# A change to a kernel

A Trainium2 kernel in raw Bass. Each change is traced through the code before it is run; then its result is given, and at the end why.

## The inputs

From the reference program:

~~~python
D_MODEL = 1024
BATCH = 1
SEQ = 1024
DEPTH = 1
HEAD_DIM_A = 128
KV_HEADS_A = 4
DILATED_GROUPS = ((128, 1), (512, 4), (2048, 16))
N_GROUPS_A = len(DILATED_GROUPS)
Q_HEADS_A = KV_HEADS_A * N_GROUPS_A
ROPE_THETA = 10000.0
GLA_HEADS = 4
GLA_DK = D_MODEL // 2 // GLA_HEADS
GLA_DV = D_MODEL // GLA_HEADS
GLA_LOWRANK = 16
GLA_GATE_TEMP = 16.0
GLA_CHUNK = 64
D_FF = -(-8 * D_MODEL // (3 * 256)) * 256
EPS = 1e-6
W_QA = Q_HEADS_A * HEAD_DIM_A
W_KA = KV_HEADS_A * HEAD_DIM_A
W_VA = KV_HEADS_A * HEAD_DIM_A
W_QB = GLA_HEADS * GLA_DK
W_KB = GLA_HEADS * GLA_DK
W_VB = GLA_HEADS * GLA_DV
W_RB = GLA_HEADS * GLA_DV
IN_SPLITS = (W_QA, W_KA, W_VA, W_QB, W_KB, W_VB, W_RB, GLA_LOWRANK, D_MODEL, D_MODEL)
D_IN = sum(IN_SPLITS)
D_OUT_A = W_VA
D_OUT_B = W_VB
kernel_name = "hybrid_dilated_attn_gla_swiglu"
_drawn_inputs = setup_inputs
def setup_inputs(seed: int = 0) -> dict:
    key = jax.random.key(seed)
    ks = jax.random.split(key, 20)
    f32 = jnp.float32
    def nrm(k, shape, scale):
        return jax.random.normal(k, shape, f32) * scale
    L = DEPTH
    return {
        "x": jax.random.normal(ks[0], (BATCH, SEQ, D_MODEL), f32),
        "positions": jax.random.randint(ks[1], (BATCH, 1), 0, 4096, dtype=jnp.int32)
                     + jnp.arange(SEQ, dtype=jnp.int32)[None, :],
        "norm1": 1.0 + nrm(ks[2], (L, D_MODEL), 0.05),
        "w_in": nrm(ks[3], (L, D_MODEL, D_IN), D_MODEL ** -0.5),
        "qn_a": 1.0 + nrm(ks[4], (L, HEAD_DIM_A), 0.05),
        "kn_a": 1.0 + nrm(ks[5], (L, HEAD_DIM_A), 0.05),
        "w_a_up": nrm(ks[6], (L, GLA_LOWRANK, W_KB), GLA_LOWRANK ** -0.5),
        "b_a": nrm(ks[7], (L, W_KB), 0.1),
        "gn_b": 1.0 + nrm(ks[8], (L, GLA_DV), 0.05),
        "w_proj_a": nrm(ks[9], (L, D_OUT_A, D_MODEL), D_OUT_A ** -0.5),
        "w_proj_b": nrm(ks[10], (L, D_OUT_B, D_MODEL), D_OUT_B ** -0.5),
        "w_out": nrm(ks[11], (L, D_MODEL, D_MODEL), 0.5 * D_MODEL ** -0.5),
        "norm2": 1.0 + nrm(ks[12], (L, D_MODEL), 0.05),
        "w_ffn_gate": nrm(ks[13], (L, D_MODEL, D_FF), D_MODEL ** -0.5),
        "w_ffn_up": nrm(ks[14], (L, D_MODEL, D_FF), D_MODEL ** -0.5),
        "w_ffn_down": nrm(ks[15], (L, D_FF, D_MODEL), 0.5 * D_FF ** -0.5),
    }
def setup_inputs(seed=0):
    import zlib
    import numpy as np
    out = dict(_drawn_inputs(seed))
    spreads = {}
    factors = {'norm1': 3.051,
     'qn_a': 8.0,
     'kn_a': 8.0,
     'w_a_up': 3.306,
     'b_a': 7.563,
     'gn_b': 7.083,
     'norm2': 2.828}
    for name, (base, spread) in spreads.items():
        noise = np.random.default_rng([zlib.crc32(name.encode()), seed]).standard_normal(out[name].shape)
        drawn = base * np.exp(spread * noise) if base else spread * noise
        out[name] = __import__('jax').numpy.asarray(drawn.astype(out[name].dtype))
    for name, factor in factors.items():
        out[name] = (out[name] * factor).astype(out[name].dtype)
    return out
~~~

## The kernel

This version passes the check below. Parts that the changes do not touch are left out, as marked.

~~~python
from contextlib import ExitStack
import concourse.bass as bass
from concourse import mybir
F32 = mybir.dt.float32
F32R = mybir.dt.float32r
I32 = mybir.dt.int32
ALU = mybir.AluOpType
ACT = mybir.ActivationFunctionType
AX = mybir.AxisListType
P = 128
HALF = 512
NEG = -1.0e30
# ... lines 13 to 18 left out
def decoder_layer(nc, x_d, pos_d, norm1_d, w_in_d, qn_d, kn_d, w_up_d, b_a_d, gn_d, w_pa_d, w_pb_d,
                  w_out_d, norm2_d, w_fg_d, w_fu_d, w_fd_d, inv_freq_d, out_d):
    S, D = x_d.shape[1], x_d.shape[2]
    NT = S // P
    NK = D // P
    FF = w_fg_d.shape[2]
    LR = w_up_d.shape[1]
    H = 4
    NG = 3
    DV = gn_d.shape[1]
    W_Q, W_KV, W_B = NG * H * P, H * P, H * P
    C_K = W_Q
    C_V = C_K + W_KV
    C_QB = C_V + W_KV
    C_KB = C_QB + W_B
    C_VB = C_KB + W_B
    C_RB = C_VB + H * DV
    C_AB = C_RB + H * DV
    C_G = C_AB + LR
    SCALE = float(P) ** -0.5
    EPS = 1e-6
    TEMP = 16.0
    assert S == 1024 and D == 1024 and DV == 256 and C_G + 2 * D == w_in_d.shape[2]
    TA, TB, TC = 9, 6, 6
    A0, B0, C0 = 0, H * TA, H * (TA + TB)
    NC_IT = D // (2 * P)
    D0 = C0 + NC_IT * TC
    ND_IT = FF // (2 * P)
    NU = NG * 8
    NB = NU // 2
    LV = 8
    w_in = w_in_d[0].rearrange("(kt p) n -> p kt n", p=P)
# ... lines 51 to 71 left out
    act_hi = sb("act_hi", [P, NK, S], F32R)
    act_lo = sb("act_lo", [P, NK, S], F32R)
# ... lines 74 to 78 left out
    gain1, gain2 = small[:, 0:8], small[:, 8:16]
    ssq, var, rstd = small[:, 16:24], small[:, 24:32], small[:, 32:40]
# ... lines 81 to 117 left out
    with ExitStack() as mem:
        sb = on(mem)
        hold = sb("hold", [P, NT * 64 * 2 + 4 * P + P])
        xin = sb("xin", [P, NT, D])
        junk = sb("junk", [P, D])
# ... lines 123 to 129 left out
        ab_raw = sb("ab_raw", [P, NK, LR])
        ab_w = sb("ab_w", [P, NK, 2 * LR], F32R)
# ... lines 132 to 162 left out
    with ExitStack() as mem:
        sb = on(mem)
        xk = sb("xk", [P, NT, D])
# ... lines 166 to 174 left out
    with ExitStack() as mem:
        sb = on(mem)
        hold2 = sb("hold2", [P, to_tail + 4 * S])
        xn = sb("xn", [P, NT, D])
    bank = [ctx.enter_context(nc.psum_tensor(f"bank{i}", [P, HALF], F32)) for i in range(5)]
    lvl_ps = ctx.enter_context(nc.psum_tensor("lvl_ps", [P, 2, HALF], F32))
    bank7 = ctx.enter_context(nc.psum_tensor("bank7", [P, HALF], F32))
    banks = [*(b[:, :] for b in bank), lvl_ps[:, 0, :], lvl_ps[:, 1, :], bank7[:, :]]
    s_ps, pt_ps, o_ps = banks[2], banks[3], banks[4]
    score_ps = [banks[2], banks[7]]
    x_ps = [banks[5], banks[6]]
    ok_ps = banks[7]
    bank3 = banks[3]
# ... lines 188 to 190 left out
    x_in = [sem(f"x_in{i}") for i in range(NT)]
# ... lines 192 to 197 left out
    ssq_done, var_done, rstd_done, xn_done = sem("ssq_done"), sem("var_done"), sem("rstd_done"), sem("xn_done")
    nt_ready, nt_hi, nt_lo = sem("nt_ready"), sem("nt_hi"), sem("nt_lo")
    ab_hi_done, ab_lo_done = sem("ab_hi_done"), sem("ab_lo_done")
    ab_ready, ab_done = sem("ab_ready"), sem("ab_done")
    ab_in = sem("ab_in")
# ... lines 203 to 205 left out
    t1_ready, t1_sq, t1_ss, t1_var, t1_rstd = (sem("t1_" + n) for n in ("ready", "sq", "ss", "var", "rstd"))
# ... lines 207 to 212 left out
    wgt_out, wb_in, wb_mul, wb_sum, oa_out = (sem(n) for n in ("wgt_out", "wb_in", "wb_mul", "wb_sum", "oa_out"))
# ... lines 214 to 228 left out
    mix_ready, mix_step, y_done, yhi_done, ylo_done = (sem(n) for n in
                                                       ("mix_ready", "mix_step", "y_done", "yhi_done", "ylo_done"))
    down_ready, acc_done = sem("down_ready"), sem("acc_done")
# ... lines 232 to 234 left out
        eng.wait_ge(phase_end, 4 * k)
    def alone(eng):
        eng.sem_inc(passed, 1)
    def leave_phase(eng):
# ... lines 239 to 245 stand in the diff
              8: ["v3", "m0", "l4"], 9: ["t0", "m1", "l5"], 10: ["t1", "m2", "l6"], 11: ["t2", "m3", "l7"]}
    TAIL_B = {0: ["t3", "m4"], 1: ["t4", "m5"], 2: ["t5", "m6"], 3: ["t6", "m7"], 4: ["t7"]}
    def jobs_b(s, h, tail):
        own = [(j[0], int(j[1:]), h) for j in JOBS_B.get(s, [])]
        old = [(j[0], int(j[1:]), h - 1) for j in TAIL_B.get(s, [])] if tail else []
        return old + own if s == 4 else own + old
    def rest_ps(c):
        return banks[4] if c % 2 else banks[7]
# ... lines 254 to 264 left out
            r, b = n // 2, n % 2
            return t[:, 4 * P * b + r:4 * P * b + r + 4 * P - 3:4]
        return t[:, n:n + 8 * P - 7:8]
    @block.sync
# ... lines 269 to 275 stand in the diff
                dst = dst.rearrange("p (kt n) -> p kt n", n=P)
            sp.dma_start(dst, src).then_inc(raw_in[slot_of(k)], 16)
        def free(n):
            sp.wait_ge(lo_done, n - 2)
            alone(sp)
        def load_a(h, k):
            cols = [C_V + P * h, C_K + P * h, P * h, W_KV + P * h, 2 * W_KV + P * h,
                    C_G + 4 * P * h, C_G + 4 * P * h + P, C_G + 4 * P * h + 2 * P, C_G + 4 * P * h + 3 * P]
            load(A0 + TA * h + k, k, w_in[:, :, bass.ds(cols[k], P)])
# ... lines 285 to 289 left out
        with sp.Fori(1, H) as h:
# ... lines 291 to 293 left out
        with sp.Fori(0, H) as h:
            cols = [C_KB + P * h, C_QB + P * h, C_VB + DV * h, C_VB + DV * h + P,
                    C_RB + DV * h, C_RB + DV * h + P]
            for k in range(TB):
                free(B0 + TB * h + k)
                load(B0 + TB * h + k, k, w_in[:, :, bass.ds(cols[k], P)])
        def load_c(i, k):
            free(C0 + TC * i + k)
# ... lines 302 to 308 left out
        def load_output(i):
            src = oa_d[i] if i < H else ob_d[i - H]
            alone(sp)
            sp.dma_start(stage[:, i % 4, :], src).then_inc(stage_in[i % 4], 16)
        load_c(0, 0)
        load_c(0, 1)
        sp.wait_ge(f_done, 36 * H)
        sp.wait_ge(el_done, 4 * H)
        sp.wait_ge(vb_ready, 4 * H)
        sp.wait_ge(oa_out, 16 * H)
# ... lines 319 to 321 left out
        sp.wait_ge(ob_out, 16 * (H - 1))
        for i in range(4, N_ST):
            sp.wait_ge(stage_lo, i - 3)
            load_output(i)
        for k in range(3, TC):
            load_c(0, k)
        with sp.Fori(1, NC_IT) as i:
            for k in range(TC):
# ... lines 330 to 340 left out
        for tt in range(NT):
            sp.wait_ge(acc_done, 16 * (NC_IT + ND_IT - 1) + 2 * tt + 2)
            sp.dma_start(out_t[:, tt, :], xk[:, tt, :]).then_inc(out_done, 16)
        sp.wait_ge(out_done, 16 * NT)
    @block.gpsimd
    def _(pool):
# ... lines 347 to 356 left out
        def norm_rstd(j, size):
            for i in range(NT // size):
                cols = slice(size * i, size * i + size)
                pool.wait_ge(var_done, NT * j + size * i + size)
                pool.tensor_tensor(rstd[:, cols], var[:, cols], mhalf[:, 0:size],
                                   ALU.pow).then_inc(rstd_done, size)
# ... lines 363 to 380 left out
        for i in range(2):
            pool.dma_start(w_up[LR * i:LR * i + LR, :], w_up_d[0]).then_inc(const_in, 16)
# ... lines 383 to 388 left out
        def pool_rope(h, j):
# ... lines 390 to 396 left out
            pool.tensor_tensor(rs[:, :, 0:64], qg[:, :, 64:128], sin_b, ALU.mult).then_inc(t1_sin, 1)
# ... lines 398 to 415 left out
        def merge_weights(h):
# ... lines 417 to 419 left out
            pool.dma_start(wd.rearrange("g c t -> c g t"), e8[:, :, :]).then_inc(wgt_out, 16)
            pool.wait_ge(wgt_out, 16 * h + 16)
# ... lines 422 to 425 left out
        def merge_sum(h):
            pool.wait_ge(wb_mul, 3 * h + 3)
            pool.tensor_tensor(wb[:, 0, :], wb[:, 0, :], wb[:, 1, :], ALU.add).then_inc(wb_sum, 1)
            pool.wait_ge(wb_sum, 2 * h + 1)
            pool.tensor_tensor(wb[:, 0, :], wb[:, 0, :], wb[:, 2, :], ALU.add).then_inc(wb_sum, 1)
# ... lines 431 to 435 left out
        with pool.Fori(1, H) as h:
# ... lines 437 to 464 left out
        def pool_head(h, tail):
            def pool_d(p):
                for lv in range(8):
# ... lines 468 to 477 left out
                    if lv < 7:
# ... lines 479 to 481 left out
                        pool.tensor_tensor(dv[:, :, 0, :], ref, bv[:, :, 0, :], ALU.subtract).then_inc(d_done, 1)
                        pool.tensor_tensor(dv[:, :, 1, :], bv[:, :, 1, :], ref, ALU.subtract).then_inc(d_done, 1)
                    else:
                        bv = bp.rearrange("p (n m) -> p n m", m=P)
                        dv = dst.rearrange("p (n m) -> p n m", m=P)
                        ref = bv[:, :, P - 1:P].broadcast_to([P, 2, P])
                        pool.tensor_tensor(dv, ref, bv, ALU.subtract).then_inc(d_done, 2)
            last = ["o0", "o1", "o2", "o3"]
# ... lines 490 to 496 stand in the diff
                elif w[0] == "o":
                    pool_o(h, int(w[1]))
                elif w[0] == "O":
# ... lines 500 to 516 left out
        with pool.Fori(1, H) as h:
# ... lines 518 to 523 left out
        def load_gates(i, w):
# ... lines 525 to 528 left out
            pool.dma_start(gl[:, xh, :, :], src[:, :, HALF * xh:HALF * xh + HALF]).then_inc(gl_in[xh], 16)
        load_gates(0, 0)
        load_gates(0, 1)
        for tt in range(NT):
            pool.dma_start(xk[:, tt, :], x_t[:, tt, :]).then_inc(xk_in, 16)
        load_gates(0, 2)
        load_gates(0, 3)
        with pool.Fori(1, NC_IT) as i:
            for w in range(4):
                load_gates(i, w)
        norm_rstd(1, 4)
    @block.scalar
    def _(act):
# ... lines 542 to 574 stand in the diff
        act.activation(sin_t[:, :, :], tra[:, :, :], ACT.Sin).then_inc(sin_done, 1)
        act.wait_ge(pos_step, 16)
        act.activation(cos_t[:, :, :], trb[:, :, :], ACT.Sin).then_inc(sin_done, 1)
        act.preload_act_table_set("natural_log_exp_and_others")
        act.wait_ge(ab_ready, 2)
        act.copy(ab_t[:, 0:HALF], banks[2][0:2 * LR, :]).then_inc(ab_done, 1)
        act.copy(ab_t[:, HALF:S], banks[3][0:2 * LR, :]).then_inc(ab_done, 1)
# ... lines 582 to 587 left out
        def act_head_a(h, behind):
            for s in range(2 * TA):
                k, xh = s // 2, s % 2
                if xh == 0:
                    act.wait_ge(st_ready, 2 * TA * h + 2 * k)
                    hi_tile(k + 2, 3 * h + (k + 2) // 3 + 1)
                act.wait_ge(st_ready, 2 * TA * h + s + 1)
                if k == 0:
                    act.wait_ge(vtr_ready, 6 * h)
                    dst = v_raw[:, HALF * xh:HALF * xh + HALF]
# ... lines 598 to 604 left out
                act.copy(dst, banks[xh]).then_inc(st_evac, 1)
                if k > 4:
                    act.wait_ge(st_evac, 2 * TA * h + s + 1)
                    act.dma_start(gate_d[bass.ds(4 * h + k - 5, 1)].rearrange("a p t -> (a p) t")
                                  [:, HALF * xh:HALF * xh + HALF], gbuf[:, xh, :]).then_inc(gate_out[xh], 16)
                for job in JOBS_A.get(s, []):
                    j = int(job[1:])
                    if job[0] == "v":
                        act.wait_ge(vtr_ready, 6 * h + j + 1)
                        act.wait_ge(pv_ready, NB * h)
                        act.copy(vt[:, 4 * j:4 * j + 4, :],
                                 x_ps[X_ORDER.index(job) % 2].rearrange("p (u d) -> p u d", d=P)
                                 ).then_inc(v_evac, 1)
                    elif job[0] == "a":
                        act.wait_ge(t1_ready, 8 * h + j + 1)
                        act.wait_ge(rot_done, 16 * h + 2 * j)
                        act.activation(rc[:, :, :],
                                       x_ps[X_ORDER.index(job) % 2].rearrange("p (t d) -> p t d", d=P),
                                       ACT.Square).then_inc(t1_sq, 1)
                    elif job[0] == "b":
                        act.wait_ge(t2_ready, 8 * h + j + 1)
                        act.wait_ge(s_ready, NB * h)
                        act.copy(qk_t[:, j // 2, HALF * (j % 2):HALF * (j % 2) + HALF],
                                 x_ps[X_ORDER.index(job) % 2]).then_inc(t2_evac, 1)
                    else:
                        if 2 <= j < NB + 2:
# ... lines 631 to 640 left out
                            act.copy(o, i_).then_inc(pt_evac, 1)
                        if j < NB:
                            act.wait_ge(neg_max, NB * h + j + 1)
                            for i in range(2):
# ... lines 645 to 648 left out
                                act.activation(t, t, ACT.Exp, bias=nmax[:, u:u + 1], scale=SCALE,
                                               accum_out=stats[:, NU + u:NU + u + 1]).then_inc(p_done, 1)
# ... lines 651 to 654 left out
            act.copy(stat_sb[:, :], pt_ps[0:2 * NU, 0:P]).then_inc(stat_sbd, 1)
        act_head_a(0, False)
        with act.Fori(1, H) as h:
            act_head_a(h, True)
        act.wait_ge(gate_out[0], 16 * 2 * NK)
        act.wait_ge(gate_out[1], 16 * 2 * NK)
        leave_phase(act)
        enter_phase(act, 2)
        def act_head(h, tail):
# ... lines 664 to 666 left out
            act.copy(w_up_h[:, :], w_up[:, bass.ds(P * h, P)]).then_inc(up_copied, 1)
            act.copy(b_a_h[:, :], b_a[:, bass.ds(h, 1)]).then_inc(up_copied, 1)
# ... lines 669 to 678 left out
            def act_e(p):
# ... lines 680 to 684 left out
                if tail:
# ... lines 686 to 688 left out
                if tail:
# ... lines 690 to 692 left out
            for s in range(2 * TB):
                k, xh = s // 2, s % 2
                if xh == 0:
                    act.wait_ge(st_ready, base + 2 * k)
                    hi_tile(k + 2, B0 // 3 + 2 * h + (k + 2) // 3 + 1)
                act.wait_ge(st_ready, base + s + 1)
                if k == 0:
                    act.wait_ge(l_ready, 8 * h)
                    act.copy(kf[:, HALF * xh:HALF * xh + HALF], banks[xh]).then_inc(st_evac, 1)
# ... lines 702 to 709 stand in the diff
                        act.wait_ge(vb_ready, 4 * h + (s - 5 if s >= 6 else 0))
                        act.copy(raw2[:, xh, :], banks[xh]).then_inc(st_evac, 1)
                    else:
                        act.wait_ge(ob_gated, 4 * h)
                        act.copy(g_t[:, (s - 8) // 2, HALF * xh:HALF * xh + HALF], banks[xh]).then_inc(st_evac, 1)
                for kind, j, jh in jobs_b(s, h, tail):
                    if kind == "z":
                        act_z(j)
                    elif kind == "v":
# ... lines 719 to 724 stand in the diff
                        act.wait_ge(kh_ready, 8 * h + j + 1)
                        act.wait_ge(kv_ready, 8 * h)
                        act.copy(khat[:, j, :], s_ps[:, P * (j % 4):P * (j % 4) + P]).then_inc(kh_evac, 1)
                    else:
# ... lines 729 to 731 left out
                if tail and s == 2:
                    act_silu(h - 1)
                if not tail and s == 1:
                    act_weights(H - 1)
        E_AFTER = {2: 0, 3: 1, 5: 2, 6: 3}
        def act_silu(h):
            act.wait_ge(st_evac, 2 * B0 + 2 * TB * (h + 1))
            act.activation(g_t[:, :, :], g_t[:, :, :], ACT.Silu).then_inc(g_done, 1)
            act.preload_act_table_set("natural_log_exp_and_others")
        def act_square(h, j, ps):
# ... lines 742 to 744 left out
            act.activation(osq[:, :], ps[:, 0:DV], ACT.Square,
                           accum_out=ost[:, 0, j:j + 1]).then_inc(o_sq, 1)
# ... lines 747 to 754 left out
        def act_t(h, j):
            act.wait_ge(obt_ready, 8 * h + j + 1)
            act.wait_ge(ob_out, 16 * h)
            act.copy(ob_t[:, :, P * j:P * j + P],
                     bank3[:, 0:2 * P].rearrange("p (e t) -> p e t", e=2)).then_inc(obt_evac, 1)
        act_head(0, False)
        with act.Fori(1, H) as h:
            act_head(h, True)
        def split_hi(i):
            if i == 0:
                act.wait_ge(kh_ready, 8 * H)
                act.wait_ge(att_done, 8 * H)
            if i == H:
                act.wait_ge(st_ready, 2 * B0 + 2 * TB * H)
            if i < N_ST:
                act.wait_ge(stage_in[i % 4], 16 * (i // 4 + 1))
                src = stage[:, i % 4, :]
            else:
                act.wait_ge(ob_gated, 4 * (H - 1) + 2 * (i - N_ST) + 2)
                src = ob_t[:, i - N_ST, :]
            dst = oa_hi[:, i, :] if i < H else act_hi[:, i - H, :]
# ... lines 776 to 791 stand in the diff
                elif k < 5:
# ... lines 793 to 799 stand in the diff
            f, xh = w // 2, w % 2
# ... lines 801 to 807 stand in the diff
                        act.wait_ge(gl_in[xh], 16 * (2 * i + k // 2 + 1))
                        act.activation(gl[:, xh, :, :], gl[:, xh, :, :], ACT.Sigmoid).then_inc(sig_done, 1)
# ... lines 810 to 818 stand in the diff
                if k in (0, 2):
                    for xh in range(2):
                        w = k + xh
                        act.wait_ge(mix_ready, 8 * it + 4 * (k // 2) + xh + 1)
                        act.wait_ge(y_done, 4 * it + (w - 1 if w >= 2 else 0))
                        act.activation(gl[:, xh, 0, :], banks[xh], ACT.Silu).then_inc(sig_done, 1)
# ... lines 825 to 831 stand in the diff
    @block.vector
    def _(dve):
        def lo_tile(n, k, width=1024):
# ... lines 835 to 870 stand in the diff
        steps = [0]
        def step(ins):
            steps[0] += 1
# ... lines 874 to 876 left out
        step(dve.tensor_tensor(ang[:, :, :], posf[:, :, None].broadcast_to([P, NT, 64]),
                               invf[:, None, :].broadcast_to([P, NT, 64]), ALU.mult))
        for shift, t in ((0.0, tra), (0.25, trb)):
            tt_ = t[:, :, :]
            step(dve.tensor_scalar(tt_, ang[:, :, :], 1.0 / TWO_PI, shift, ALU.mult, ALU.add))
            step(dve.tensor_scalar(tt_, tt_, ROUND, -ROUND, ALU.add, ALU.add))
            r1 = red[:, :, :]
            step(dve.scalar_tensor_tensor(out=r1, in0=tt_, scalar=-PI_C1, in1=ang[:, :, :],
                                          op0=ALU.mult, op1=ALU.add))
            step(dve.scalar_tensor_tensor(out=r1, in0=tt_, scalar=-PI_C2, in1=r1, op0=ALU.mult, op1=ALU.add))
            step(dve.scalar_tensor_tensor(out=r1, in0=tt_, scalar=-PI_C3, in1=r1, op0=ALU.mult, op1=ALU.add))
            step(dve.tensor_scalar(tt_, r1, shift * TWO_PI, PI_SAFE, ALU.add, ALU.min))
# ... lines 889 to 892 left out
        dve.tensor_scalar(parf[:, :], parj[:, :], NEG, None, ALU.mult).then_inc(par_done, 1)
# ... lines 894 to 910 left out
        def merge_diffs(h):
# ... lines 912 to 916 left out
            dve.wait_ge(wgt_out, 16 * h)
            for g in range(NG):
                dve.tensor_tensor(like(e8[:, g, :], g), order(st8[:, 0, g, :], g), like(mm8[:, :], g),
                                  ALU.subtract).then_inc(c_diff, 1)
        def merge_norm(h):
            for g in range(NG):
                dve.wait_ge(c_exp, 3 * h + g + 1)
                merge_step(dve.tensor_tensor(like(z8[:, g, :], g), order(st8[:, 1, g, :], g), like(e8[:, g, :], g),
                                             ALU.mult), 8 * h + 4 + g)
# ... lines 926 to 928 left out
            for g in range(NG):
                dve.tensor_tensor(e8[:, g, :], e8[:, g, :], z8[:, NG, :], ALU.mult).then_inc(c_wgt, 1)
        def merge_mul(h, g):
            dve.wait_ge(wb_in, 16 * h + 16)
            dve.wait_ge(u_done, NB * h + NB)
            ut = u_t[:, 8 * g:8 * g + 8, :]
            if g == 0:
                w_, u_ = wb[:, 0, :].rearrange("p (u q) -> p u q", u=8), ut
            elif g == 1:
                w_ = wb[:, 1, :].rearrange("p (b j r) -> p b j r", b=2, r=4)
                u_ = ut.rearrange("p (r b) j -> p b j r", b=2)
            else:
                w_ = wb[:, 2, :].rearrange("p (i r) -> p i r", r=8)
                u_ = ut.rearrange("p r i -> p i r")
            dve.tensor_tensor(w_, w_, u_, ALU.mult).then_inc(wb_mul, 1)
        def dve_head_a(h, behind):
            for s in range(2 * TA):
# ... lines 946 to 948 left out
                for job in JOBS_A.get(s, []):
                    j = int(job[1:])
                    if job[0] == "a":
# ... lines 952 to 954 left out
                        dve.tensor_reduce(qk_st[:, 0, j, :], rc[:, :, :], AX.X, ALU.add).then_inc(t1_ss, 1)
                        dve.wait_ge(t1_ss, n + 1)
                        dve.tensor_scalar(qk_st[:, 1, j, :], qk_st[:, 0, j, :], 1.0 / P, EPS,
                                          ALU.mult, ALU.add).then_inc(t1_var, 1)
                        dve.wait_ge(t1_rstd, n + 1)
                        dve.wait_ge(t1_sin, n)
                        gain = k_gain if j < 2 else q_gain
                        for i in range(4):
                            dve.scalar_tensor_tensor(out=qg[:, i, :], in0=ps[:, i, :], scalar=qk_st[:, 2, j, i:i + 1],
                                                     in1=gain[:, :], op0=ALU.mult, op1=ALU.mult).then_inc(t1_gain, 1)
# ... lines 965 to 967 left out
                        dve.tensor_tensor(rc[:, :, :].rearrange("p t (a f) -> p t a f", a=2),
                                          qg[:, :, :].rearrange("p t (a f) -> p t a f", a=2), cb,
                                          ALU.mult).then_inc(t1_cos, 1)
                        dve.tensor_tensor(rs[:, :, 64:128], qg[:, :, 0:64], sin_t[:, 4 * (j % 2):4 * (j % 2) + 4, :],
                                          ALU.mult).then_inc(t1_cos, 1)
# ... lines 973 to 975 left out
                        dve.tensor_tensor(rot[:, j % 2, :, 0:64], rc[:, :, 0:64], rs[:, :, 0:64],
                                          ALU.subtract).then_inc(rot_done, 1)
                        dve.tensor_tensor(rot[:, j % 2, :, 64:128], rc[:, :, 64:128], rs[:, :, 64:128],
                                          ALU.add).then_inc(rot_done, 1)
                    elif job[0] == "s":
                        if j < NB:
# ... lines 982 to 994 left out
                            dve.tensor_scalar(nmax[:, 2 * j:2 * j + 2], stats[:, 2 * j:2 * j + 2], -SCALE, None,
                                              ALU.mult).then_inc(neg_max, 1)
# ... lines 997 to 1014 left out
        def dve_head(h, tail):
            def dve_z(xh):
# ... lines 1017 to 1020 left out
                dve.tensor_scalar(zm[:, :], o_ps, b_a_h[:, 0:1], 0.0, ALU.add, ALU.min).then_inc(z_min, 1)
# ... lines 1022 to 1026 left out
                for c in range(4):
                    cols = slice(HALF * xh + P * c, HALF * xh + P * c + P)
                    dve.tensor_tensor_scan(bcum[:, cols], zm[:, P * c:P * c + P], za[:, P * c:P * c + P], 0.0,
                                           ALU.add, ALU.subtract).then_inc(b_done, 1)
            def dve_f(p):
                cols = slice(2 * P * p, 2 * P * p + 2 * P)
# ... lines 1033 to 1037 left out
                for lv in range(7):
                    m = 64 >> lv
                    dve.wait_ge(e_done, 36 * h + 9 * p + lv + 1)
                    fv, ev, kv, qv = (t.rearrange("p (n two m) -> p n two m", two=2, m=m) for t in
                                      (fbuf[:, p % 2, lv, :], dbuf[:, lv, :], kf[:, cols], qf[:, cols]))
                    dve.tensor_tensor(fv[:, :, 0, :], kv[:, :, 0, :], ev[:, :, 0, :], ALU.mult)
                    dve.tensor_tensor(fv[:, :, 1, :], qv[:, :, 1, :], ev[:, :, 1, :], ALU.mult).then_inc(f_done, 1)
                dve.wait_ge(e_done, 36 * h + 9 * p + 8)
                dve.tensor_tensor(fbuf[:, p % 2, 7, :], kf[:, cols], dbuf[:, 7, :], ALU.mult).then_inc(f_done, 1)
                dve.wait_ge(e_done, 36 * h + 9 * p + 9)
                t = qh[:, cols]
                dve.tensor_tensor(t, qf[:, cols], t, ALU.mult).then_inc(f_done, 1)
            def dve_l(c):
# ... lines 1051 to 1053 left out
                for b in range(2):
                    dve.tensor_tensor(lvm[:, 4 * b:4 * b + 4, :],
                                      lvl_ps[:, b, :].rearrange("p (l t) -> p l t", t=P),
                                      gmask[:, 4 * b:4 * b + 4, :], ALU.mult).then_inc(l_mask, 1)
# ... lines 1058 to 1060 left out
                dve.tensor_reduce(att[:, c, :], lvm[:, :, :].rearrange("p l t -> p t l"), AX.X,
                                  ALU.add).then_inc(att_done, 1)
            for s in range(2 * TB):
                k, xh = s // 2, s % 2
                if xh == 0:
                    lo_tile(B0 + TB * h + k + 2, k + 2)
                for kind, j, jh in jobs_b(s, h, tail):
                    if kind == "z":
                        dve_z(j)
                    elif kind == "l":
                        if not tail and j == 0:
# ... lines 1072 to 1076 left out
                    dve_f(F_AFTER[s])
                if tail and s == 4:
                    dve_gate(h - 1)
                if not tail and s == 0:
# ... lines 1081 to 1088 stand in the diff
            dve.wait_ge(o_sq, n + 1)
            if c == 0:
                dve.tensor_copy(state[:, 1, :], ps[:, DV:2 * DV]).then_inc(state_done, 1)
            else:
                dve.wait_ge(state_done, n)
                dve.wait_ge(el_done, 4 * h + c // 2 + 1)
                dve.scalar_tensor_tensor(out=state[:, (c + 1) % 2, :], in0=state[:, c % 2, :],
                                         scalar=elast[:, c:c + 1], in1=ps[:, DV:2 * DV],
                                         op0=ALU.mult, op1=ALU.add).then_inc(state_done, 1)
            dve.tensor_scalar(ost[:, 1, c:c + 1], ost[:, 0, c:c + 1], 1.0 / DV, EPS,
                              ALU.mult, ALU.add).then_inc(o_var, 1)
        def dve_gate(h):
            dve.wait_ge(g_done, h + 1)
            for j in range(4):
                e, xh = j // 2, j % 2
                dve.wait_ge(obt_evac, 8 * h + 4 * xh + 4)
                t = ob_t[:, e, HALF * xh:HALF * xh + HALF]
                dve.scalar_tensor_tensor(out=t, in0=t, scalar=gn[:, e:e + 1],
                                         in1=g_t[:, e, HALF * xh:HALF * xh + HALF], op0=ALU.mult,
                                         op1=ALU.mult).then_inc(ob_gated, 1)
        dve_head(0, False)
        with dve.Fori(1, H) as h:
            dve_head(h, True)
        def split_lo(i):
            dve.wait_ge(stage_hi, i + 1)
            src = stage[:, i % 4, :] if i < N_ST else ob_t[:, i - N_ST, :]
            hi, lo = (oa_hi[:, i, :], oa_lo[:, i, :]) if i < H else (act_hi[:, i - H, :], act_lo[:, i - H, :])
            dve.tensor_tensor(lo, src, hi.bitcast(F32), ALU.subtract).then_inc(stage_lo, 1)
        for c in range(4, 8):
            dve_m(H - 1, c, rest_ps(c))
            if c > 4:
# ... lines 1120 to 1132 stand in the diff
                        make_y(w)
                        f, xh = w // 2, w % 2
                        dve.wait_ge(yhi_done, 4 * it + w + 1)
                        dve.tensor_tensor(y_lo[:, f, HALF * xh:HALF * xh + HALF], yf[:, xh, :],
                                          y_hi[:, f, HALF * xh:HALF * xh + HALF].bitcast(F32),
                                          ALU.subtract).then_inc(ylo_done, 1)
                if k == 4:
# ... lines 1140 to 1145 stand in the diff
                        if d == 0:
# ... lines 1147 to 1153 stand in the diff
                dve.wait_ge(sig_done, 4 * i + w + 1)
                dve.wait_ge(y_done, 4 * i + w)
                dve.wait_ge(yhi_done, 4 * i + (w - 1 if w >= 2 else 0))
                dve.wait_ge(ylo_done, 4 * i + (w - 1 if w >= 2 else 0))
                dve.tensor_tensor(ya[:, :], banks[xh], gl[:, xh, 0, :], ALU.mult).then_inc(mix_step, 1)
# ... lines 1159 to 1166 stand in the diff
                f, xh = w // 2, w % 2
                dve.wait_ge(mix_ready, 8 * it + 4 * f + xh + 3)
                dve.wait_ge(sig_done, 4 * it + w + 1)
                dve.wait_ge(yhi_done, 4 * it + (w - 1 if w >= 2 else 0))
                dve.wait_ge(ylo_done, 4 * it + (w - 1 if w >= 2 else 0))
                dve.tensor_tensor(yf[:, xh, :], banks[2 + xh], gl[:, xh, 0, :], ALU.mult).then_inc(y_done, 1)
            finish_pair(it, D0 + TC * i, last, swiglu)
        with dve.Fori(0, ND_IT - 1) as i:
# ... lines 1175 to 1177 left out
    def _(pe):
        def three(ps, lhs_hi, lhs_lo, rhs_hi, rhs_lo, first, last):
            pe.matmul(ps, lhs_hi, rhs_hi, start=first, stop=False)
            pe.matmul(ps, lhs_hi, rhs_lo, start=False, stop=False)
            return pe.matmul(ps, lhs_lo, rhs_hi, start=False, stop=last)
        def stream(ps, k, hi, lo, xh, kts=NK, staged=0):
            for kt in range(kts):
                if staged:
                    pe.wait_ge(stage_lo, staged + kt + 1)
                cols = slice(P * kt, P * kt + P)
                t = slice(HALF * xh, HALF * xh + HALF)
                mm = three(ps, w_hi[:, slot_of(k), cols], w_lo[:, slot_of(k), cols],
                           hi[:, kt, t], lo[:, kt, t], kt == 0, kt == kts - 1)
            return mm
        def norm_turn(j, xt):
            for g in range(2 * NK):
                xh, kt = g // NK, g % NK
                pe.wait_ge(xn_done, 8 * j + 4 * xh + 4)
                if j and g == 0:
                    pe.wait_ge(y_done, 4 * NC_IT)
                if j and g == 4:
                    pe.wait_ge(acc_done, 16 * NC_IT)
                if g >= 8:
                    pe.wait_ge(nt_lo, 16 * j + g - 7)
                for i in range(4):
                    tt = 4 * xh + i
                    mm = pe.transpose(banks[g % 8][:, P * i:P * i + P],
                                      xt[:, tt, P * kt:P * kt + P], ident[:, :])
# ... lines 1206 to 1214 stand in the diff
                mm = pe.matmul(banks[2 + xh][0:2 * LR, :], ab_w[:, kt, :], act_lo[:, kt, t], start=False,
                               stop=(kt == NK - 1))
            mm.then_inc(ab_ready, 1)
        leave_phase(pe)
        def pe_head_a(h, behind):
# ... lines 1220 to 1278 left out
            for s in range(2 * TA):
# ... lines 1280 to 1284 left out
                stream(banks[xh], k, act_hi, act_lo, xh).then_inc(st_ready, 1)
# ... lines 1286 to 1321 left out
        def pe_head(h, tail):
# ... lines 1323 to 1344 left out
            def pe_l(c):
                p, cols = c // 2, slice(P * (c % 2), P * (c % 2) + P)
# ... lines 1347 to 1354 left out
                ct = slice(P * c, P * c + P)
# ... lines 1356 to 1358 left out
                pe.transpose(s_ps[:, P * (c % 4):P * (c % 4) + P], fbuf[:, p % 2, 7, cols], ident[:, :]
                             ).then_inc(kh_ready, 1)
            for s in range(2 * TB):
# ... lines 1362 to 1365 left out
                stream(banks[xh], k, act_hi, act_lo, xh).then_inc(st_ready, 1)
                if s in after_a:
                    pe.wait_ge(*after_a[s])
                if not tail and s == 4:
                    pe.wait_ge(t2_evac, 8 * H)
                for kind, j, jh in jobs_b(s, h, tail):
# ... lines 1372 to 1379 left out
        def pe_m(h, c, ps=ok_ps, other=0):
            n = 8 * h + c
            p, cols = c // 2, slice(P * (c % 2), P * (c % 2) + P)
# ... lines 1383 to 1400 left out
        with pe.Fori(1, H) as h:
# ... lines 1402 to 1406 left out
        leave_phase(pe)
        def pair(it, n0, src_a, src_b, kts_a, first=False):
            for k in range(4):
# ... lines 1410 to 1415 stand in the diff
                        stream(banks[xh], k, *src_a, xh, kts_a).then_inc(mix_ready, 1)
                    else:
                        stream(banks[2 + xh], k, *src_b, xh, staged=H if first and k == 1 and xh == 0 else 0
                               ).then_inc(mix_ready, 1)
            pe.wait_ge(lo_done, n0 + TC)
            for d in range(16):
                tt, nh = d // 2, d % 2
                if d % 8 == 0:
                    pe.wait_ge(ylo_done, 4 * it + 3 + d // 8)
                pe.wait_ge(acc_done, 16 * it + (d - 3 if d >= 4 else 0))
                cols = slice(P * tt, P * tt + P)
                for kt in range(2):
                    out = slice(HALF * nh, HALF * nh + HALF)
                    mm = three(banks[4 + d % 4], y_hi[:, kt, cols], y_lo[:, kt, cols],
                               w_hi[:, slot_of(4 + kt), out], w_lo[:, slot_of(4 + kt), out], kt == 0, kt == 1)
                mm.then_inc(down_ready, 1)
        pe.wait_ge(st_evac, 2 * B0 + 2 * TB * H)
        pe.wait_ge(l_mask, 16 * H)
        pe.wait_ge(stage_lo, H)
        pair(0, C0, (oa_hi, oa_lo), (act_hi, act_lo), H, first=True)
# ... lines 1436 to 1442 stand in the diff
_INS = ["x", "positions", "norm1", "w_in", "qn_a", "kn_a", "w_a_up", "b_a", "gn_b", "w_proj_a", "w_proj_b",
        "w_out", "norm2", "w_ffn_gate", "w_ffn_up", "w_ffn_down"]
def kernel(**inputs):
# ... lines 1446 to 1457 left out
~~~

## The check

Each version is built for the chip and then run in the instruction-level simulator with its race detector on. The run must end, and the outputs must be finite and agree with the reference within bounds. A version can fail by a data race, a semaphore race, a deadlock, NaN or inf, wrong values, a read of memory that it has not written, or a refusal by the build. The simulator fills memory that was never written with NaN and refuses most reads of bytes that still belong to an earlier tile. The race detector takes semaphore waits and drains, with what follows from them, as order. Queue order serves between TensorE's matmuls and transposes, except in the row-tile case below; on another engine it does not order a compute instruction's write after an earlier compute instruction's read, whatever the distance. It also counts as data races, when nothing orders them, two engines on one PSUM bank and 32-partition quadrant, reads included; two matmuls from different row tiles of one tiling mode into one bank and quadrant; and two Pool instructions in which different Q7 cores both read or both write the same 16 partitions, the cores being counted from each operand's start partition. A wait on an engine's compute instruction covers its earlier compute instructions. Most reads of SBUF or PSUM bytes last written under another tensor's name are refused, padding included.

## Change 1, to the kernel above

~~~diff
--- before.py
+++ after.py
@@ -239,7 +239,7 @@
         eng.drain().then_inc(phase_end, 1)
     JOBS_A = {2: ["v0", "v1"], 3: ["v2", "a0"], 4: ["v3", "a1"], 5: ["v4", "a2", "b0"],
               6: ["v5", "a3", "b1"], 7: ["a4", "b2"], 8: ["a5", "b3", "s0"], 9: ["a6", "b4", "s1"],
-              10: ["a7", "b5", "s2", "s3"], 11: ["b6", "s4", "s5"], 12: ["b7", "s6"], 13: ["s7", "s8"],
+              10: ["a7", "b5", "s2"], 11: ["b6", "s3", "s4"], 12: ["b7", "s5", "s6"], 13: ["s7", "s8"],
               14: ["s9", "s10"], 15: ["s11"], 16: ["s12", "s13"], 17: ["s14"]}
     X_ORDER = [j for s in sorted(JOBS_A) for j in JOBS_A[s] if j[0] in "vab"]
     JOBS_B = {0: ["z0"], 1: ["z1"], 4: ["l0"], 5: ["v0", "l1"], 6: ["v1", "l2"], 7: ["v2", "l3"],
@@ -269,7 +269,8 @@
     def _(sp):
         for i in range(NT):
             sp.dma_start(xin[:, i, :], x_t[:, i, :]).then_inc(x_in[i], 16)
-        sp.dma_start(ab_raw[:, :, :], w_in[:, :, C_AB:C_AB + LR]).then_inc(ab_in, 16)
+            if i == 3:
+                sp.dma_start(ab_raw[:, :, :], w_in[:, :, C_AB:C_AB + LR]).then_inc(ab_in, 16)
         def load(n, k, src, parts=None):
             dst = w_raw[:, slot_of(k), :] if parts is None else w_raw[:, slot_of(k), 0:parts]
             if len(src.shape) == 3:
@@ -490,7 +491,7 @@
             if tail:
                 work = ["O4", "O5", "d0", "O6", "d1", "O7", "d2", "G0", "d3"] + last
             else:
-                work = ["d0", "W0", "d1", "d2", "S0", "d3"] + last
+                work = ["d0", "W0", "d1", "S0", "d2", "d3"] + last
             for w in work:
                 if w[0] == "d":
                     pool_d(int(w[1]))
@@ -542,33 +543,30 @@
         def hi_tile(k, turn, width=1024):
             act.wait_ge(raw_in[slot_of(k)], 16 * turn)
             act.copy(w_hi[:, slot_of(k), 0:width], w_raw[:, slot_of(k), 0:width]).then_inc(hi_done, 1)
-        def norm_hi(j, xt, gain, jk):
+        def norm_hi(j, gain):
             def square(tt):
-                n = NT * j + tt
-                if j == 0:
-                    act.wait_ge(x_in[tt], 16)
-                    if n:
-                        act.wait_ge(ssq_done, n)
-                else:
-                    act.wait_ge(acc_done, 16 * (NC_IT - 1) + 2 * tt + 2)
-                act.activation(jk(tt), xt[:, tt, :], ACT.Square,
+                act.wait_ge(x_in[tt], 16)
+                if tt:
+                    act.wait_ge(ssq_done, tt)
+                act.activation(junk[:, :], xin[:, tt, :], ACT.Square,
                                accum_out=ssq[:, tt:tt + 1]).then_inc(ssq_done, 1)
-            first = 4 if j == 0 else NT
-            for tt in range(first):
-                square(tt)
+            if j == 0:
+                for tt in range(4):
+                    square(tt)
             for g in range(2 * NK):
                 xh, kt = g // NK, g % NK
-                if g % 2 == 0 and first + g // 2 < NT:
-                    square(first + g // 2)
+                if j == 0 and g % 2 == 0 and g < NK:
+                    square(4 + g // 2)
+                if j == 0 and g == 4:
+                    act.wait_ge(ab_in, 16)
+                    act.copy(ab_w[:, :, 0:LR], ab_raw[:, :, :]).then_inc(ab_hi_done, 1)
                 if g == 0 and j == 0:
                     act.wait_ge(gain_in, 16)
                 act.wait_ge(nt_ready, 16 * j + g + 1)
                 act.activation(act_hi[:, kt, HALF * xh:HALF * xh + HALF], banks[g % 8], ACT.Copy,
                                scale=gain[:, kt:kt + 1]).then_inc(nt_hi, 1)
         act.preload_act_table_set("natural_log_exp_and_others")
-        norm_hi(0, xin, gain1, lambda tt: junk[:, :])
-        act.wait_ge(ab_in, 16)
-        act.copy(ab_w[:, :, 0:LR], ab_raw[:, :, :]).then_inc(ab_hi_done, 1)
+        norm_hi(0, gain1)
         hi_tile(0, 1)
         hi_tile(1, 1)
         act.wait_ge(pos_step, 9)
@@ -702,8 +700,6 @@
                 elif k == 1:
                     act.mul(qf[:, HALF * xh:HALF * xh + HALF], banks[xh], SCALE).then_inc(st_evac, 1)
                 else:
-                    if not tail and s == 4:
-                        act.wait_ge(wgt_out, 16 * H)
                     if not tail and s == 8:
                         act.wait_ge(oa_out, 16 * H)
                     if s < 8:
@@ -719,6 +715,8 @@
                         e, vh = j // 2, j % 2
                         act.wait_ge(vb_ready, 4 * h + j + 1)
                         act.wait_ge(kv_ready, 8 * h)
+                        if not tail and j == 0:
+                            act.wait_ge(wgt_out, 16 * H)
                         act.copy(vtok[:, 4 * vh:4 * vh + 4, P * e:P * e + P],
                                  bank3.rearrange("p (c d) -> p c d", d=P)).then_inc(vb_evac, 1)
                     elif kind == "l":
@@ -776,16 +774,20 @@
             act.copy(dst, src).then_inc(stage_hi, 1)
         for c in range(4, 8):
             act_square(H - 1, c, rest_ps(c))
-            split_hi(2 * (c - 4)) if c < 7 else None
+            if c < 7:
+                split_hi(2 * (c - 4))
             act_normed(H - 1, c, rest_ps(c))
             act_t(H - 1, c - 1)
-            split_hi(2 * (c - 4) + 1) if c < 7 else act_silu(H - 1)
+            if c < 7:
+                split_hi(2 * (c - 4) + 1)
+        act_silu(H - 1)
         act_t(H - 1, 7)
+        hi_tile(2, C0 // 3 + 1)
         for i in range(6, H + 2 * H):
             split_hi(i)
         leave_phase(act)
         enter_phase(act, 3)
-        def pair_loop(i, it0, first, turn0, last, fn):
+        def pair_loop(i, it0, turn0, fn, start=False, end=False):
             for k in range(TC):
                 if k == 0:
                     act.wait_ge(down_ready, 16 * (it0 + i))
@@ -793,7 +795,7 @@
                     act.wait_ge(mix_ready, 8 * (it0 + i) + 2 * k)
                 else:
                     act.wait_ge(down_ready, 16 * (it0 + i) + 16)
-                if not (last and k >= 4):
+                if not (end and k >= 4) and not (start and k == 0):
                     hi_tile(k + 2, turn0 + 2 * i + (k + 2) // 3 + 1)
                 fn(k)
         def hi_y(it, w):
@@ -801,7 +803,7 @@
             act.wait_ge(y_done, 4 * it + w + 1)
             act.wait_ge(down_ready, 16 * it)
             act.copy(y_hi[:, f, HALF * xh:HALF * xh + HALF], yf[:, xh, :]).then_inc(yhi_done, 1)
-        with act.Fori(0, NC_IT) as i:
+        def merge_pair(i, start, end):
             def merge(k):
                 if k in (0, 2):
                     for xh in range(2):
@@ -810,9 +812,17 @@
                 if k in (1, 3):
                     hi_y(i, k - 1)
                     hi_y(i, k)
-            pair_loop(i, 0, C0, C0 // 3, False, merge)
-        act.wait_ge(mix_ready, 8 * NC_IT)
-        norm_hi(1, xk, gain2, lambda tt: xn[:, tt, :])
+                if k == 4 and end:
+                    for tt in range(NT):
+                        act.wait_ge(acc_done, 16 * (NC_IT - 1) + 2 * tt + 2)
+                        act.activation(xn[:, tt, :], xk[:, tt, :], ACT.Square,
+                                       accum_out=ssq[:, tt:tt + 1]).then_inc(ssq_done, 1)
+            pair_loop(i, 0, C0 // 3, merge, start=start)
+        merge_pair(0, True, False)
+        with act.Fori(1, NC_IT - 1) as i:
+            merge_pair(i, False, False)
+        merge_pair(NC_IT - 1, False, True)
+        norm_hi(1, gain2)
         def ffn(i, last):
             it = NC_IT + i
             def silu(k):
@@ -825,7 +835,7 @@
                 if k in (1, 3):
                     hi_y(it, k - 1)
                     hi_y(it, k)
-            pair_loop(i, NC_IT, D0, D0 // 3, last, silu)
+            pair_loop(i, NC_IT, D0 // 3, silu, end=last)
         with act.Fori(0, ND_IT - 1) as i:
             ffn(i, False)
         ffn(ND_IT - 1, True)
@@ -835,36 +845,33 @@
             dve.wait_ge(hi_done, n + 1)
             dve.tensor_tensor(w_lo[:, slot_of(k), 0:width], w_raw[:, slot_of(k), 0:width],
                               w_hi[:, slot_of(k), 0:width].bitcast(F32), ALU.subtract).then_inc(lo_done, 1)
-        def norm_lo(j, xt, xo, gain, size):
-            def variance(i):
-                cols = slice(size * i, size * i + size)
-                dve.wait_ge(ssq_done, NT * j + size * i + size)
-                dve.tensor_scalar(var[:, cols], ssq[:, cols], 1.0 / D, EPS,
-                                  ALU.mult, ALU.add).then_inc(var_done, size)
-            def normed(tt):
-                if size == 1:
-                    variance(tt)
-                dve.wait_ge(rstd_done, NT * j + size * (tt // size) + size)
-                dve.tensor_scalar(xo[:, tt, :], xt[:, tt, :], rstd[:, tt:tt + 1], None,
-                                  ALU.mult).then_inc(xn_done, 1)
-            if size > 1:
-                for i in range(NT // size):
-                    variance(i)
-            for tt in range(4):
-                normed(tt)
-            for g in range(2 * NK):
-                xh, kt = g // NK, g % NK
-                if g % 2 == 0 and g < NK:
-                    normed(4 + g // 2)
-                dve.wait_ge(nt_hi, 16 * j + g + 1)
-                hs = act_hi[:, kt, HALF * xh:HALF * xh + HALF].bitcast(F32)
-                dve.scalar_tensor_tensor(out=act_lo[:, kt, HALF * xh:HALF * xh + HALF], in0=banks[g % 8],
-                                         scalar=gain[:, kt:kt + 1], in1=hs, op0=ALU.mult,
-                                         op1=ALU.subtract).then_inc(nt_lo, 1)
-        norm_lo(0, xin, xin, gain1, 1)
-        dve.wait_ge(ab_hi_done, 1)
-        dve.tensor_tensor(ab_w[:, :, LR:2 * LR], ab_raw[:, :, :], ab_w[:, :, 0:LR].bitcast(F32),
-                          ALU.subtract).then_inc(ab_lo_done, 1)
+        def variance(j, size, i):
+            cols = slice(size * i, size * i + size)
+            dve.wait_ge(ssq_done, NT * j + size * i + size)
+            dve.tensor_scalar(var[:, cols], ssq[:, cols], 1.0 / D, EPS, ALU.mult, ALU.add).then_inc(var_done, size)
+        def normed(j, size, tt):
+            xt, xo = (xk, xn) if j else (xin, xin)
+            dve.wait_ge(rstd_done, NT * j + size * (tt // size) + size)
+            dve.tensor_scalar(xo[:, tt, :], xt[:, tt, :], rstd[:, tt:tt + 1], None, ALU.mult).then_inc(xn_done, 1)
+        def norm_lo(j, g, gain):
+            xh, kt = g // NK, g % NK
+            dve.wait_ge(nt_hi, 16 * j + g + 1)
+            hs = act_hi[:, kt, HALF * xh:HALF * xh + HALF].bitcast(F32)
+            dve.scalar_tensor_tensor(out=act_lo[:, kt, HALF * xh:HALF * xh + HALF], in0=banks[g % 8],
+                                     scalar=gain[:, kt:kt + 1], in1=hs, op0=ALU.mult,
+                                     op1=ALU.subtract).then_inc(nt_lo, 1)
+        for tt in range(4):
+            variance(0, 1, tt)
+            normed(0, 1, tt)
+        for g in range(2 * NK):
+            if g % 2 == 0 and g < NK:
+                variance(0, 1, 4 + g // 2)
+                normed(0, 1, 4 + g // 2)
+            if g == 6:
+                dve.wait_ge(ab_hi_done, 1)
+                dve.tensor_tensor(ab_w[:, :, LR:2 * LR], ab_raw[:, :, :], ab_w[:, :, 0:LR].bitcast(F32),
+                                  ALU.subtract).then_inc(ab_lo_done, 1)
+            norm_lo(0, g, gain1)
         lo_tile(0, 0)
         lo_tile(1, 1)
         dve.wait_ge(pos_in, 16 * 2)
@@ -1081,8 +1088,11 @@
                     merge_diffs(H - 1)
                 if not tail and s == 1:
                     merge_norm(H - 1)
-                if not tail and 4 <= s <= 6:
-                    merge_mul(H - 1, s - 4)
+                if not tail and s == 3:
+                    merge_mul(H - 1, 0)
+                if not tail and s == 4:
+                    merge_mul(H - 1, 1)
+                    merge_mul(H - 1, 2)
         F_AFTER = {2: 0, 3: 1, 5: 2, 7: 3}
         def dve_m(h, c, ps):
             n = 8 * h + c
@@ -1120,13 +1130,14 @@
                 split_lo(2 * (c - 5))
                 split_lo(2 * (c - 5) + 1)
         dve_gate(H - 1)
+        lo_tile(C0 + 2, 2)
         for i in range(6, H + 2 * H):
             split_lo(i)
         leave_phase(dve)
         enter_phase(dve, 3)
-        def finish_pair(it, n0, last, make_y):
+        def finish_pair(it, n0, last, make_y, start=False, beside=None):
             for k in range(TC):
-                if k != 4 and not (last and k == 5):
+                if k != 4 and not (last and k == 5) and not (start and k == 0):
                     lo_tile(n0 + k + 2, k + 2)
                 if k in (1, 3):
                     for w in (k - 1, k):
@@ -1140,6 +1151,8 @@
                     for d in range(16):
                         if d == 4 and not last:
                             lo_tile(n0 + k + 2, k + 2)
+                        if beside:
+                            beside(d)
                         tt, nh = d // 2, d % 2
                         dve.wait_ge(down_ready, 16 * it + d + 1)
                         t = xk[:, tt, HALF * nh:HALF * nh + HALF]
@@ -1147,7 +1160,7 @@
                             dve.wait_ge(acc_done, 16 * it)
                             dve.wait_ge(xk_in, 16 * NT)
                         dve.tensor_tensor(t, banks[4 + d % 4], t, ALU.add).then_inc(acc_done, 1)
-        with dve.Fori(0, NC_IT) as i:
+        def merge_pair(i, start=False, beside=None):
             def merge(w):
                 f, xh = w // 2, w % 2
                 dve.wait_ge(mix_ready, 8 * i + 4 * f + xh + 3)
@@ -1159,8 +1172,21 @@
                 dve.tensor_tensor(yb[:, :], banks[2 + xh], gl[:, xh, 1, :], ALU.mult).then_inc(mix_step, 1)
                 dve.wait_ge(mix_step, 8 * i + 2 * w + 2)
                 dve.tensor_tensor(yf[:, xh, :], ya[:, :], yb[:, :], ALU.add).then_inc(y_done, 1)
-            finish_pair(i, C0 + TC * i, False, merge)
-        norm_lo(1, xk, xn, gain2, 4)
+            finish_pair(i, C0 + TC * i, False, merge, start, beside)
+        def norm2_first(d):
+            if d == 10:
+                variance(1, 4, 0)
+            if 12 <= d:
+                normed(1, 4, d - 12)
+        merge_pair(0, start=True)
+        with dve.Fori(1, NC_IT - 1) as i:
+            merge_pair(i)
+        merge_pair(NC_IT - 1, beside=norm2_first)
+        variance(1, 4, 1)
+        for g in range(2 * NK):
+            if g % 2 == 0 and g < NK:
+                normed(1, 4, 4 + g // 2)
+            norm_lo(1, g, gain2)
         def ffn(i, last):
             it = NC_IT + i
             def swiglu(w):
@@ -1206,9 +1232,9 @@
                 mm.then_inc(nt_ready, 1)
         pe.wait_ge(pool_const, 2)
         norm_turn(0, xin)
-        pe.wait_ge(nt_lo, 16)
         pe.wait_ge(ab_lo_done, 1)
         for xh in range(2):
+            pe.wait_ge(nt_lo, 16 if xh else 11)
             t = slice(HALF * xh, HALF * xh + HALF)
             for kt in range(NK):
                 pe.matmul(banks[2 + xh][0:2 * LR, :], ab_w[:, kt, :], act_hi[:, kt, t], start=(kt == 0), stop=False)
@@ -1410,6 +1436,8 @@
                 f = k // 2
                 pe.wait_ge(lo_done, n0 + k + 1)
                 for xh in range(2):
+                    if kts_a == NK and k == 0 and xh == 1:
+                        pe.wait_ge(nt_lo, 32)
                     w = 2 * f + xh
                     if k % 2 == 0:
                         pe.wait_ge(y_done, 4 * it + (w - 1 if w >= 2 else 0))
@@ -1436,7 +1464,7 @@
         with pe.Fori(1, NC_IT) as i:
             pair(i, C0 + TC * i, (oa_hi, oa_lo), (act_hi, act_lo), H)
         norm_turn(1, xn)
-        pe.wait_ge(nt_lo, 32)
+        pe.wait_ge(nt_lo, 16 + 9)
         with pe.Fori(0, ND_IT) as i:
             pair(NC_IT + i, D0 + TC * i, (act_hi, act_lo), (act_hi, act_lo), NK)
     ctx.close()
~~~

### Trace

1. Hunks, in order.
 - JOBS_A: `s3` moves from slot 10 to 11, `s5` from 11 to 12.
 - SP: the `ab_raw` DMA moves to just after the fourth `xin` load (`ab_in`).
 - Pool: `S0` moves before `d2`.
 - ACT `norm_hi`: squares only for j == 0, `ab_w` high copy at g == 4.
 - ACT: the `wgt_out` wait moves from s == 4 to job v0. `hi_tile(2, C0 // 3 + 1)` is pulled before phase 3.
 - ACT: the merge loop is peeled, with the norm-2 squares at k == 4 of the last pair (`xn`, `ssq`).
 - DVE: `variance`/`normed`/`norm_lo` are split, and the ab low part is at g == 6. `merge_mul` is at s == 3 and 4. `lo_tile(C0 + 2, 2)` is early. `norm2_first` runs inside the last merge pair.
 - PE: `nt_lo` waits become 11/16 and 25/32.

2. JOBS_A. Do PE, ACT and DVE still agree, and are inputs ready? ACT and DVE print loops over the same dictionary. PE's consumer is left out. Score order stays s0..s14. Both moved jobs go later, so s3 and s5 still follow their b jobs; s4 stays in slot 11, after b5 in 10. `X_ORDER` holds only v, a, b and is unchanged. No printed line breaks.

3. ab chain. ACT at g == 4 waits `ab_in` 16, which SP issues after load 3 with no wait. DVE at g == 6 waits `ab_hi_done` 1. ACT's g == 4 copy needs nothing from DVE's g == 6 beyond `ssq_done`, its own, and `nt_ready` for g ≤ 3. PE's g ≤ 7 turns need no `nt_lo`. No cycle.

4. Norm 1. `square(tt)` waits `ssq_done` tt, so `junk` has one writer at a time. `variance(0, 1, tt)` waits `ssq_done` tt+1, so ACT's read of `xin[:, tt]` ends before `normed` overwrites it. Squares 4..7 fall at g = 0, 2, 4, 6, as the old condition gave.

5. PE ab matmuls. With xh = 0 the wait is `nt_lo` 11: g = 0..10 finished. Operands are g = 0..7. Bank 2 was last used by g = 10. With xh = 1 the wait is 16: bank 3's g = 11 and all second-half tiles are finished. DVE and ACT may still read banks 3 to 7 while bank 2 is written; those are different banks.

6. Merge of the last head A. DVE s == 3 runs `merge_mul(H-1, 0)` and waits `wb_in`, from Pool's W0. W0 follows d0, whose bcum is from the z jobs at s = 0, 1, and needs the weights from `merge_norm` at s == 1, whose exponentials ACT makes at s == 1. Pool's S0 then waits `wb_mul` 3h+3 (= 12), finished at DVE s == 4. Does DVE at s ≤ 4 need d2? `F_AFTER` is {2: 0, 3: 1, 5: 2, 7: 3}, so p = 2 is first used at s = 5. `l0` at s = 4 uses p = 0. No cycle.

7. Removed `wgt_out` wait before ACT's `raw2` write at s == 4. Could `raw2` lie over `e8`, which the weights DMA reads? The layout is left out. Other order: `E_AFTER = {2: 0, 3: 1, ...}` has ACT do the exponentials of pair 1 at s = 3, from Pool's d1. Pool's list is d0, W0, d1, and W0 contains `pool.wait_ge(wgt_out, 16 * h + 16)`. So ACT at s = 4 is already behind the finished DMA, provided `act_e` waits `d_done` as its name and place suggest; its waits are left out. The explicit wait still stands before the first `vtok` write. `oa_out` still guards s == 8.

8. Early tile C0+2. C0 = 60, turn 21; the old k = 0 expression gave C0//3 + 0 + 1 = 21. `w_hi` slot 2 was last read by the final B stream. ACT has passed `st_ready` 2·B0 + 2·TB·H in `split_hi(H)`, at c = 6. DVE's `lo_tile(C0 + 2, 2)` waits `hi_done` 63, so it is behind that too. Who loads it? SP's visible loop resumes at `range(3, TC)`, so `load_c(0, 2)` sits in the unseen lines before the `ob_out` wait, ahead of stages 4 and up. It depends on no later ACT work that is printed. `start` skips the duplicates on both engines, so the counts of `hi_done` and `lo_done` stay equal.

9. Peeled loops. Trips 0, then 1..2, then 3 (NC_IT = 4): four pairs, as before. In trip 3, ACT at k = 4 waits `mix_ready` 32, does `hi_tile(6)`, then squares tt = 0..7 on `acc_done` 48 + 2tt + 2. DVE's `lo_tile` at d == 4 needs that `hi_tile`, which precedes the squares. DVE k == 5 needs ACT's k = 5 tile, which follows squares needing `acc_done` 64; all 16 accumulates are before k == 5. No cycle.

10. `norm2_first`. At d = 10 ten accumulates have been issued; `variance(1, 4, 0)` waits `ssq_done` 12, which needs `acc_done` 56, d ≤ 7. Pool then gives `rstd_done` 12; its remaining gate loads serve mixing already finished, though their waits are left out. At d = 12..15 `normed` 0..3 reads `xk` 0..3. Is the same-engine read after write ordered? The Trainium skill's VectorE page warns that the DRAIN does not make it safe. The chain `acc_done` 56, `ssq_done`, `var_done`, `rstd_done` 12 closes it. For tt = 4..7, `rstd_done` 16 rests on `acc_done` 64.

11. `xn` written early. ACT used to reach these squares after `down_ready` 64; now down matmuls of pair 3 may still read `y_hi`/`y_lo`. Does `xn` overlap them? It begins after `hold2` of `to_tail + 4 * S` elements. This fits a reservation that keeps `y_hi` and `y_lo`, but the offsets are left out. For `oa_hi`/`oa_lo`, `mix_ready` 32 covers the readers, the same value as the removed wait. `ya`, `yb`, `gl` and `yf` are finished by `y_done` 16 and `acc_done` 50. DVE's write of `xn[:, tt]` follows ACT's through `ssq_done`.

12. PE norm turn 1. g = 0 waits `xn_done` 12 and `y_done` 16, freeing banks 0 to 3. g = 4 waits `acc_done` 64 for banks 4 to 7. DVE issues d = 15's accumulate without needing `nt_hi`. `act_hi` rewrites follow `mix_ready` 32 on ACT; DVE's last merge wait is 24+4+1+3 = 32, covering `act_lo`.

13. FFN start. `nt_lo` 25 covers g = 0..8: first-half tiles and bank 0's last reader. At k == 0, xh == 1, `kts_a == NK` holds (8) and 32 is waited before bank 1 and the second half. Merge pairs pass H = 4 and skip it.

14. Every printed dependency has a line that closes it. The riskiest new access is ACT's early `xn[:, tt, :]` square beside running down matmuls; `mix_ready` 32 and the `hold2` offset close it, the latter partly unseen. Second is the moved `wgt_out` wait, closed through d1 after W0. The forecast is a pass.

Verdict before the run: it passes the check (chance of passing: 85 in 100).

### Result

The version passed the check.

## Why change 1 passed

A near version failed with a data race:

~~~text
PsumBankConflict: PSUM bank conflict (core 0): PE WRITE(bank2) and the earlier Activation READ(bank2) both use PSUM bank 2, partitions 0-31, and nothing orders them: the earlier instruction is Activation instruction #20 and engine PE is only synchronized with Activation instructions through #17.
Prior Instruction I-1195 : ACT Activation wait:S[nt_ready]>=11 out=[dt.float32r@act_hi_set+2560:[[8192, 128], [1, 512]]] in=[dt.float32@bank2_set:[[512, 128], [1, 512]], 0, dt.float32@small_set+2:[[128, 128], [1, 1]], 0] func=ActivationFunctionType.Copy  update:S[nt_hi]++1
[cut]
~~~

From that version to this one:

~~~diff
--- before.py
+++ after.py
@@ -1235,5 +1235,5 @@
         pe.wait_ge(ab_lo_done, 1)
         for xh in range(2):
-            pe.wait_ge(nt_lo, 8 * xh + 8)
+            pe.wait_ge(nt_lo, 16 if xh else 11)
             t = slice(HALF * xh, HALF * xh + HALF)
             for kt in range(NK):
@@ -1465,5 +1465,5 @@
             pair(i, C0 + TC * i, (oa_hi, oa_lo), (act_hi, act_lo), H)
         norm_turn(1, xn)
-        pe.wait_ge(nt_lo, 24)
+        pe.wait_ge(nt_lo, 16 + 9)
         with pe.Fori(0, ND_IT) as i:
             pair(NC_IT + i, D0 + TC * i, (act_hi, act_lo), (act_hi, act_lo), NK)
~~~

The easiest break was bank reuse between the norm transposes and the matmuls now started before all of `nt_lo`. `norm_turn` places step g in `banks[g % 8]`, so bank 2 serves g = 2 and g = 10.

`pe.wait_ge(nt_lo, 16 if xh else 11)` holds the xh = 0 matmuls until DVE's step g = 10 is done. That step itself waits `nt_hi` 11, so both bank 2 readers have finished.

The near version waited `8 * xh + 8`, that is 8. This covered the data in tiles g = 0..7, and `norm_turn` had already waited 8 at g = 15. Its message names ACT's read with `nt_ready>=11`, which is g = 10, as instruction #20, with PE synchronized only through #17. Three copies separate g = 7 from g = 10, which matches.

The second edit has the same shape. `nt_lo` 24 leaves out g = 8, the last reader of bank 0, which the FFN's first stream writes; 25 includes it. That spot failing alone is not run. Bank 1 and the second half of the tiles are held by `pe.wait_ge(nt_lo, 32)`.

The deciding rule, that two engines on one bank and 32-partition quadrant need an order, reads included, is in the message and in the Trainium skill's PSUM page.

On a chip. No chip run of this version is shown, and a pass in the simulator leaves that open.

The trace in hindsight. The forecast was right. Step 5 decided it: it checked `nt_lo` 11 against bank 2's last user, g = 10, not merely against operands g = 0..7. Step 13 did the same for 25 and bank 0.

Steps 2, 7, 8, 10 and 11 rested in part on left-out lines: PE's use of `JOBS_A`, the waits of `act_e`, the place of `load_c(0, 2)`, the waits of `load_gates`, and the offsets in `hold2`. Step 12's weight fell on printed waits. The clean run settles for the simulator that the early `xn` squares, the early tile and the moved `wgt_out` wait cause no race or deadlock. It does not show which unseen lines keep them safe. The trace named no second fault.

To carry over. When a wait for a whole pass is loosened to a partial count so that matmuls start early, check the count against the last reader of each PSUM bank to be overwritten, as well as against the operands that are read.
